# A change to a kernel

A Trainium2 kernel in raw Bass for eight cores. Each change is traced through the code before it is run; then its result is given, and at the end why.

## The inputs

From the reference program:

~~~python
D_MODEL = 1024
BATCH = 8
SEQ = 2048
DEPTH = 1
DEC_BATCH = 128
DEC_SEQ = 1
MIX_WIDTH = 2 * D_MODEL
CONV_CH = MIX_WIDTH // 2
CONV_GROUPS = 16
SHORT_CONV_W = 3
SSM_CH = MIX_WIDTH - CONV_CH
SSM_HEAD_DIM = 64
SSM_HEADS = SSM_CH // SSM_HEAD_DIM
SSM_GROUPS = 2
SSM_STATE = 128
SSM_CONV_W = 4
SSM_CHUNK = 128
XBC_CH = SSM_CH + 2 * SSM_GROUPS * SSM_STATE
IN_COLS = 3 * CONV_CH + SSM_CH + XBC_CH + SSM_HEADS
D_FF = 4 * D_MODEL
ALPHA = (2 * DEPTH) ** 0.25
BETA = (8 * DEPTH) ** -0.25
LN_EPS = 1e-5
RMS_EPS = 1e-5
def setup_inputs(seed: int = 0) -> dict:
    key = jax.random.key(seed)
    ks = jax.random.split(key, 32)
    f32 = jnp.float32
    nrm = lambda k, shape, s: jax.random.normal(k, shape, f32) * s
    dt0 = jnp.exp(jax.random.uniform(ks[20], (DEPTH, SSM_HEADS), f32, np.log(1e-3), np.log(1e-1)))
    return {
        'x_prompt': nrm(ks[0], (BATCH, SEQ, D_MODEL), 1.0),
        'x_sample': nrm(ks[1], (DEC_BATCH, DEC_SEQ, D_MODEL), 1.0),
        'state_conv': nrm(ks[2], (DEPTH, DEC_BATCH, SHORT_CONV_W - 1, CONV_CH), 1.0),
        'state_ssm_conv': nrm(ks[3], (DEPTH, DEC_BATCH, SSM_CONV_W - 1, XBC_CH), 1.0),
        'state_ssm': nrm(ks[4], (DEPTH, DEC_BATCH, SSM_HEADS, SSM_HEAD_DIM, SSM_STATE), 0.1),
        'c_prompt': nrm(ks[5], (BATCH, D_MODEL), 1.0),
        'c_sample': nrm(ks[6], (DEC_BATCH, D_MODEL), 1.0),
        'w_ada': nrm(ks[7], (DEPTH, D_MODEL, 6 * D_MODEL), 0.1 * D_MODEL ** -0.5),
        'b_ada': nrm(ks[8], (DEPTH, 6 * D_MODEL), 0.01),
        'w_in': nrm(ks[9], (DEPTH, D_MODEL, IN_COLS), D_MODEL ** -0.5),
        'conv_w': nrm(ks[10], (DEPTH, SHORT_CONV_W, CONV_CH), SHORT_CONV_W ** -0.5),
        'conv_norm_w': 1.0 + nrm(ks[11], (DEPTH, CONV_CH), 0.02),
        'ssm_conv_w': nrm(ks[12], (DEPTH, SSM_CONV_W, XBC_CH), SSM_CONV_W ** -0.5),
        'ssm_conv_b': nrm(ks[13], (DEPTH, XBC_CH), 0.01),
        'dt_bias': dt0 + jnp.log(-jnp.expm1(-dt0)),
        'a_log': jnp.log(jax.random.uniform(ks[14], (DEPTH, SSM_HEADS), f32, 1.0, 16.0)),
        'd_skip': 1.0 + nrm(ks[15], (DEPTH, SSM_HEADS), 0.02),
        'ssm_norm_w': 1.0 + nrm(ks[16], (DEPTH, SSM_CH), 0.02),
        'w_out': nrm(ks[17], (DEPTH, MIX_WIDTH, D_MODEL), BETA * MIX_WIDTH ** -0.5),
        'ln1_g': 1.0 + nrm(ks[18], (DEPTH, D_MODEL), 0.02),
        'ln1_b': nrm(ks[19], (DEPTH, D_MODEL), 0.01),
        'w_up': nrm(ks[21], (DEPTH, D_MODEL, D_FF), D_MODEL ** -0.5),
        'w_down': nrm(ks[22], (DEPTH, D_FF, D_MODEL), BETA * D_FF ** -0.5),
        'ln2_g': 1.0 + nrm(ks[23], (DEPTH, D_MODEL), 0.02),
        'ln2_b': nrm(ks[24], (DEPTH, D_MODEL), 0.01),
    }
~~~

## The kernel

This version passes the check below. Parts that the changes do not touch are left out, as marked.

~~~python
import numpy as np
from contextlib import ExitStack
import concourse.bass as bass
import concourse.mybir as mybir
from concourse.bass_utils import run_bass_kernel_spmd
F32 = mybir.dt.float32
BF16 = mybir.dt.bfloat16
AF = mybir.ActivationFunctionType
ALU = mybir.AluOpType
AX = mybir.AxisListType
T = 2048
NS = 16
NTOK = T + NS
ALPHA = 2.0 ** 0.25
LN_EPS = 1e-5 / (ALPHA * ALPHA)
RMS_EPS = 1e-5
NSLOT = 5
# ... lines 18 to 20 left out
V_BADA, V_CW, V_CNW, V_SCW, V_SCB = 0, 48, 72, 80, 128
V_L1G, V_L1B, V_L2G, V_L2B = 140, 148, 156, 164
V_DCH, V_ALCH, V_DTBCH, V_SNWCH = 172, 180, 188, 196
# ... lines 24 to 28 left out
def bc(ap, shape):
    return ap.broadcast_to(shape)
def mm(pe, out, pairs):
    last = None
    for i, (l, m) in enumerate(pairs):
        last = pe.matmul(out, lhsT=l, rhs=m, start=(i == 0), stop=(i == len(pairs) - 1))
    return last
def heads(ap):
    return ap.rearrange("p (h x) -> p h x", x=64)
def build_program():
    nc = bass.Bass("TRN2", target_bir_lowering=False)
    din = lambda n, sh: nc.dram_tensor(n, sh, F32, kind="ExternalInput").ap()
    dout = lambda n, sh: nc.dram_tensor(n, sh, F32, kind="ExternalOutput").ap()
    xT_d = din("xT", [4, 128, 4096])
    xsT_d = din("xsT", [128, 8 * NS])
    cT_d = din("cT", [128, 8 * 17])
# ... lines 45 to 50 stand in the diff
    cst_d = din("consts", [128, NC_])
    yT_d = dout("yT", [4, 128, 4096])
    ysT_d = dout("ysT", [128, 8 * NS])
# ... lines 54 to 56 left out
    ncs_d = dout("ncs", [128, 8 * NS * 2])
    nscs_d = dout("nscs", [128, 12 * NS * 3])
    nss_d = dout("nss", [NS, 128, 1024])
    bc_d = nc.dram_tensor("bc_rows", [NS, 512], F32, kind="Internal").ap()
    with ExitStack() as es:
        sem = lambda n: es.enter_context(nc.semaphore(n))
        sb = lambda n, sh, dt=F32: es.enter_context(nc.sbuf_tensor("s_" + n, sh, dt))
# ... lines 64 to 67 left out
        vecs = sb("vecs", [128, NV])
        cst = sb("cst", [128, NC_])
        mod = sb("mod", [128, 48, 17])
        cTf = sb("cTf", [128, 8, 17])
        cTb = sb("cTb", [128, 8, 17], BF16)
# ... lines 73 to 76 left out
        DI = sb("DI", [128, 8, 128], BF16)
# ... lines 78 to 82 left out
        wdt = sb("wdt", [128, 8, 16], BF16)
        A2 = sb("A2", [128, 8])
        B2 = sb("B2", [128, 8])
# ... lines 86 to 88 left out
        stsc = sb("stsc", [128, 12, NS, 3])
# ... lines 90 to 93 left out
        small = sb("small", [128, 64])
        psum = es.enter_context(nc.psum_tensor("pb", [128, 4096], F32))
        psumb = psum.bitcast(BF16)
        pb = [psum[:, i * 512:(i + 1) * 512] for i in range(8)]
# ... lines 98 to 103 left out
        r2f = lambda off, n: R2[:, off:off + n]
        r2b = lambda off, n: R2b[:, 2 * off:2 * off + n]
# ... lines 106 to 108 left out
        ones = cst[:, C_ONES:C_ONES + 128]
        blocks = []
        def addblk(d):
# ... lines 112 to 118 stand in the diff
                B_XBC.append(addblk(D_XBC + n))
            for _ in range(3 if n < 6 else 1):
                B_ADA.append(addblk(D_ADA + len(B_ADA)))
        B_Z = [addblk(D_Z + c) for c in range(4)]
        B_CONV = [[addblk(D_CONV + 3 * kb + g) for g in range(3)] for kb in range(4)]
        B_OUT = {}
        for cb, h in ((1, 1), (2, 0), (2, 1), (3, 0), (3, 1)):
            B_OUT[cb, h] = addblk(D_OUT + 2 * cb + h)
        B_UP, B_DN = [], []
        for q in range(4):
# ... lines 129 to 138 stand in the diff
        d_out = sem("d_out")
        d_wo = [sem(f"d_wo{i}") for i in range(3)]
        d_x = [sem(f"d_x{i}") for i in range(7)]
        c_act, c_dve = sem("c_act"), sem("c_dve")
        mm_ada, modv, u_act, u_dve, us_ok = sem("mm_ada"), sem("modv"), sem("u_act"), sem("u_dve"), sem("us_ok")
        mm_x, mm_xs, ac0, a_tail, tap, halo, silu, xsc, cs_ok, xcs_ok, l_ns, mm_dt, dts_ok = (
            sem(n) for n in ("mm_x", "mm_xs", "ac0", "a_tail", "tap", "halo", "silu", "xsc", "cs_ok", "xcs_ok", "l_ns", "mm_dt", "dts_ok"))
        p_dt, sp_dve, sp_act, p_cum, ac_act, ac_dve, v_a3, p_a3, a_a3 = (
            sem(n) for n in ("p_dt", "sp_dve", "sp_act", "p_cum", "ac_act", "ac_dve", "v_a3", "p_a3", "a_a3"))
        p_xT, p_bT, p_cb, p_row, p_seg, p_y, p_st, p_z, p_ss = (sem(n) for n in ("p_xT", "p_bT", "p_cb", "p_row", "p_seg", "p_y", "p_st", "p_z", "p_ss"))
        a_xt, a_btok, a_E, a_L, a_sbf, a_th, a_sq, a_rs = (sem(n) for n in ("a_xt", "a_btok", "a_E", "a_L", "a_sbf", "a_th", "a_sq", "a_rs"))
        v_xd, v_m, v_sadd, v_z, v_gate, v_fin, v_s0 = (sem(n) for n in ("v_xd", "v_m", "v_sadd", "v_z", "v_gate", "v_fin", "v_s0"))
        l_xw, l_ce, l_dec = sem("l_xw"), sem("l_ce"), sem("l_dec")
        sm_dve, sm_act, p_sT, a_bx, l_sd, v_st, p_zs, zs_ok, p_sn = (sem(n) for n in ("sm_dve", "sm_act", "p_sT", "a_bx", "l_sd", "v_st", "p_zs", "zs_ok", "p_sn"))
        p_g, p_h, p_b, p_q, a_gcs, a_cB, a_sqc, a_rsc, v_pf, v_cA, v_gb, v_ymc, v_cz, l_ncp, l_ncs = (
            sem(n) for n in ("p_g", "p_h", "p_b", "p_q", "a_gcs", "a_cB", "a_sqc", "a_rsc", "v_pf", "v_cA", "v_gb", "v_ymc", "v_cz", "l_ncp", "l_ncs"))
        mm_o, v_xs, v_dns = (sem(n) for n in ("mm_o", "v_xs", "v_dns"))
        LN = [dict((n, sem(f"{n}{j}")) for n in ("v_x", "a_lsq", "p_mean", "p_msq", "v_stat", "a_rstd", "v_ln", "l_ln", "a_ln", "v_sv")) for j in range(2)]
# ... lines 157 to 166 stand in the diff
        late_ada = lambda c: pb[7][:, 320 + (c - 16 - 6 * grp_of(c)) * 17:337 + (c - 16 - 6 * grp_of(c)) * 17]
        xdt = [R1[:, i * 1024:(i + 1) * 1024] for i in range(2)]
        xTb = R1[:, 2048:3072]
# ... lines 170 to 177 left out
        zs = [r2f(4096 + i * 2048, 2048).rearrange("p (k t) -> p k t", t=256) for i in range(2)]
        sel = r2b(8192, 2048)[0:48, :].rearrange("p (h s) -> p h s", s=128)
        nsel = r2b(9216, 2048)[0:48, :].rearrange("p (h s) -> p h s", s=128)
        Mh = [r2b(10240 + i * 1024, 2048).rearrange("p (h s) -> p h s", s=128) for i in range(2)]
        CE = [r2b(12288 + i * 1024, 2048).rearrange("p (h s) -> p h s", s=128) for i in range(2)]
        Sst, Sbf = r2f(14336, 1024), r2b(15360, 1024)
# ... lines 184 to 206 left out
        Xt.append(R2[:, 16384:16512].rearrange("p (k t) -> p k t", t=NS))
        X1 = lambda kd, t0, n: Xt[t0 // 512][:, kd, t0 % 512:t0 % 512 + n]
        wo3 = [r2b(13312 + i * 1024, 2048).rearrange("p (k c) -> p k c", c=256) for i in range(3)]
# ... lines 210 to 217 left out
        ysTr = ysT_d.rearrange("p (k t) -> p k t", t=NS)
        iters = [(kb, cc, i) for kb in range(4) for cc in range(2) for i in range(5)]
        NI = len(iters)
        sample_at = lambda s: 2 * (s // 5) + (s % 5) // 2 if s < NI and s % 5 in (1, 3) else None
# ... lines 222 to 228 stand in the diff
        for n, b in enumerate(B_Z):
            used_up[b] = (p_zs, 1)
        for kb in range(4):
# ... lines 232 to 249 left out
        h_ready = [[q * 40 + 1 + max(g for g, (f, t) in enumerate(up_order(q)) if t == i) for i in range(5)] for q in range(4)]
        wout = lambda cb, h, kk, cc: (wo3[2 * cb + h] if 2 * cb + h < 3 else wslot(B_OUT[cb, h]))[:, kk, cc * 128:(cc + 1) * 128]
        loaded = lambda b: (d_w[b % NSLOT], 16 * (b // NSLOT + 1))
        wslot = lambda b: ring[b % NSLOT]
        col = lambda b, kk, cc: wslot(b)[:, kk, cc * 128:(cc + 1) * 128]
        def load_blocks(pool, b0, b1):
            for b in range(b0, b1):
                if b >= NSLOT:
                    pool.wait_ge(*used_up[b - NSLOT])
                pool.dma_start(out=wslot(b)[:, :, :], in_=blocks[b]).then_inc(d_w[b % NSLOT], 16)
        def pe_program(pe):
            def modulation(blk0, blk1):
                for c in range(2 * blk0, 2 * blk1):
# ... lines 263 to 274 stand in the diff
                if cc == 0 and h == 0:
                    pe.wait_ge(*loaded(b))
                if n >= 3:
                    pe.wait_ge(tap, 3 * (n - 2))
                    pe.wait_ge(a_tail, n - 2)
                for i in (2 * h, 2 * h + 1):
                    if kx == 0:
                        pe.wait_ge(u_act, 4 * (i + 1))
                        pe.wait_ge(u_dve, 4 * (i + 1))
                    last = mm(pe, xps[n % 3][:, (i % 2) * 512:(i % 2 + 1) * 512], [(col(b, kk, cc), Uv[:, kk, i * 512:(i + 1) * 512]) for kk in range(8)])
                last.then_inc(mm_x, 1)
                if n >= 8 and n % 4 == 1:
                    pe.wait_ge(modv, 2 + n // 4 - 1)
                if h == 1:
                    if kx == 0:
                        pe.wait_ge(us_ok, 2)
                    mm(pe, pb[7][:, kx * 16:(kx + 1) * 16], [(col(b, kk, cc), Uv[:, kk, T:NTOK]) for kk in range(8)]).then_inc(mm_xs, 1)
                if n == 4:
                    pe.wait_ge(d_wdt, 16)
# ... lines 294 to 300 stand in the diff
                    mm(pe, pb[6][:, 256:512], [(ones, dta)]).then_inc(p_cum, 1)
# ... lines 302 to 309 stand in the diff
                    for c in range(8):
                        last = pe.transpose(out=pbb[6][0:48, c * 128:(c + 1) * 128], in_=A3[:, q * 8 + c, :], identity=identb[:])
                    last.then_inc(p_a3, 1)
# ... lines 313 to 327 stand in the diff
                for j in range(4):
                    last = pe.matmul(pb[2][:, j * 128:(j + 1) * 128], lhsT=sel[:, 4 * q + j, :], rhs=acs3[:, c * 128:(c + 1) * 128], start=True, stop=True)
                last.then_inc(p_row, 1)
            def segs(c, q):
# ... lines 332 to 335 left out
                for j in range(4):
                    last = pe.matmul(pb[3][:, j * 128:(j + 1) * 128], lhsT=sel[:, 4 * q + j, :], rhs=acs3[:, c * 128:(c + 1) * 128], start=False, stop=(j == 3))
                last.then_inc(p_seg, 1)
            def gate_proj(c, u):
# ... lines 340 to 345 left out
                pe.wait_ge(*loaded(B_Z[ku]))
                for cc in range(2):
                    last = mm(pe, pb[7][:, cc * 256:(cc + 1) * 256], [(col(B_Z[ku], kk, cc), Uv[:, kk, (c // 2) * 256:(c // 2 + 1) * 256]) for kk in range(8)])
                last.then_inc(p_z, 1)
            def state(m, g):
# ... lines 351 to 353 left out
                mm(pe, pb[6][:, :], [(Btok[m % 2][:, g * 128:(g + 1) * 128], xdtw[m % 2][:, g * 512:(g + 1) * 512])]).then_inc(p_st, 1)
            def out_heads(m, g):
# ... lines 356 to 360 left out
                for kx in range(4 * g, 4 * g + 4):
                    cs = slice((kx % 4) * 128, (kx % 4 + 1) * 128)
                    pe.matmul(pb[4 + g][:, cs], lhsT=DI[:, kx, :], rhs=ymix[:, 8 + kx, m * 128:(m + 1) * 128], start=True, stop=False)
                    for h2 in range(2):
                        h = 2 * kx + h2
                        hs, ps = slice(h * 64, (h + 1) * 64), slice(h2 * 64, (h2 + 1) * 64)
                        pe.matmul(pb[4 + g][ps, cs], lhsT=xdt[m % 2][:, hs], rhs=Mh[m % 2][:, h, :], start=False, stop=False)
                        last = pe.matmul(pb[4 + g][ps, cs], lhsT=Sbf[:, hs], rhs=CE[m % 2][:, h, :], start=False, stop=True)
                last.then_inc(p_y, 1)
            for c in range(18):
                m = c - 1
                if c < 16:
# ... lines 373 to 375 left out
                    for kx in range(8):
                        last = pe.transpose(out=pbb[0][:, kx * 128:(kx + 1) * 128], in_=ymix[:, 8 + kx, ts_], identity=identb[:])
                    last.then_inc(p_xT, 1)
                    if c >= 1:
                        pe.wait_ge(v_m, 4 * c)
# ... lines 381 to 386 stand in the diff
                        last = pe.matmul(pb[1][:, g * 128:(g + 1) * 128], lhsT=BCT[:, g, ts_], rhs=BCT[:, 2 + g, ts_], start=True, stop=True)
                    last.then_inc(p_cb, 1)
# ... lines 389 to 397 left out
                if c >= 3 and c % 2 == 1:
# ... lines 399 to 402 left out
                    for g in range(2):
                        last = mm(pe, pb[7][:, g * 256:(g + 1) * 256], [(onesb[:], sqp[:, 4 * g + kk, :]) for kk in range(4)])
                    last.then_inc(p_ss, 1)
# ... lines 406 to 409 left out
                if c == 16:
                    pe.wait_ge(v_z, 32)
                    for k in range(8):
                        last = mm(pe, pb[7][:, k * 16:(k + 1) * 16], [(col(B_Z[k // 2], kk, k % 2), Uv[:, kk, T:NTOK]) for kk in range(8)])
                    last.then_inc(p_zs, 1)
# ... lines 415 to 422 left out
            for k in range(4):
                last = pe.transpose(out=pb[0][0:16, k * 128:(k + 1) * 128], in_=xcs[:, 8 + k, :], identity=ident)
            last.then_inc(p_sT, 1)
            pe.wait_ge(sm_act, 5)
            pe.wait_ge(v_fin, 64)
            for s in range(NI + 2):
                if s < NI:
                    kb, cc, i = iters[s]
# ... lines 431 to 440 left out
                if 0 <= s - 1 < NI:
                    kb, cc, i = iters[s - 1]
# ... lines 443 to 464 left out
            for p, (t0, n) in enumerate(ORDER1):
                for kd in range(8):
                    cb, cc = divmod(kd, 2)
# ... lines 468 to 475 left out
                    if p == 0 and kd == 3:
                        pe.wait_ge(sm_act, 7)
                        for gr in range(2):
                            last = mm(pe, pb[7][:, gr * 16:(gr + 1) * 16], [(onesb[:], sqs[:, 4 * gr + kk, :]) for kk in range(4)])
# ... lines 480 to 486 left out
            for q in range(4):
                for j, (f, t) in enumerate(up_order(q)):
                    b, cc = B_UP[q][f // 2], f % 2
                    t0, n = TILES[t]
                    g = q * 40 + j
                    if cc == 0 and t == 0:
                        pe.wait_ge(*loaded(b))
# ... lines 494 to 503 left out
                    mm(pe, bank_up(q, j)[:, 0:n], [(col(b, kk, cc), Vv[:, kk, t0:t0 + n]) for kk in range(8)]).then_inc(mm_up, 1)
                    if q == 0 and j == 1:
                        ln_stats(LN[0], 4, ORDER1)
                for j, (kd, t0, n) in enumerate(dn_order(q)):
                    b, cc = B_DN[q][kd // 2], kd % 2
                    g = q * 40 + j
                    if cc == 0 and j in (kd * 5, kd):
                        pe.wait_ge(*loaded(b))
# ... lines 512 to 514 left out
                    mm(pe, bank_dn(q, j)[:, 0:n], [(col(b, kk, cc), HQ[:, kk, t0:t0 + n]) for kk in range(8)]).then_inc(mm_dn, 1)
# ... lines 516 to 518 left out
        def act_program(act):
            A = lambda out, in_, func=AF.Copy, **kw: act.activation(out=out, in_=in_, func=func, **kw)
            act.wait_ge(d_cT, 16)
            A(cTb[:], cTf[:]).then_inc(c_act, 1)
# ... lines 523 to 529 left out
            act.wait_ge(modv, 2)
            for i in range(4):
                act.wait_ge(d_xin[i], 16)
                for kk in range(0, 8, 2):
                    A(Uv[:, kk, i * 512:(i + 1) * 512], xin[i][:, kk, :], AF.Identity, scale=mod[:, 8 + kk, 0:1], bias=mod[:, kk, 0:1]).then_inc(u_act, 1)
            def silu_of(n):
# ... lines 536 to 542 stand in the diff
                act.wait_ge(mm_x, n + 1)
                if n >= 3:
# ... lines 545 to 551 stand in the diff
                if n == 8:
                    act.wait_ge(sp_dve, 1)
                    A(spt[1], spt[0], AF.Abs).then_inc(sp_act, 1)
                    act.wait_ge(sp_act, 1)
# ... lines 556 to 578 stand in the diff
                Q = 4 * c + q
                act.wait_ge(p_row, Q + 1)
                if Q >= 2:
# ... lines 582 to 655 left out
            def sample_bx(j):
# ... lines 657 to 660 left out
                for k in range(8):
                    last = A(T1s[:, k * 128:(k + 1) * 128], BCb[j % 2][:, (k // 4) * 128:(k // 4 + 1) * 128], AF.Copy, scale=xdts[:, k, j:j + 1])
                last.then_inc(a_bx, 1)
            act.wait_ge(v_cz, 2)
            for s in range(NI + 2):
                if s < NI:
                    kb, cc, i = iters[s]
# ... lines 668 to 756 left out
        def dve_program(dve):
            def tt(out, in0, in1, op):
                return dve.tensor_tensor(out=out, in0=in0, in1=in1, op=op)
            def ts(out, in0, s1, s2=None, op0=ALU.mult, op1=None):
                if op1 is None:
                    return dve.tensor_scalar(out=out, in0=in0, scalar1=s1, scalar2=None, op0=op0)
                return dve.tensor_scalar(out=out, in0=in0, scalar1=s1, scalar2=s2, op0=op0, op1=op1)
            def stt(out, in0, s, in1, op0=ALU.mult, op1=ALU.add):
                return dve.scalar_tensor_tensor(out=out, in0=in0, scalar=s, in1=in1, op0=op0, op1=op1)
            dve.wait_ge(d_cst, 16)
            dve.wait_ge(d_vecs, 16)
            for kx in range(8):
                last = ts(DI[:, kx, :], ident, vecs[:, V_DCH + kx:V_DCH + kx + 1])
            last.then_inc(c_dve, 1)
            ts(maskb[:], bc(cst[:, C_MGT:C_MGT + 128].unsqueeze(1), [128, 4, 128]), MASKED).then_inc(c_dve, 1)
            dve.wait_ge(c_act, 6)
            ts(aneg[:], aneg[:], -1.0).then_inc(c_dve, 1)
            ts(anegch[:], anegch[:], -1.0).then_inc(c_dve, 1)
# ... lines 775 to 791 stand in the diff
                src = (pb[7][:, 320:320 + (c1 - c0) * 17].rearrange("p (c x) -> p c x", x=17) if grp
                       else pb[5][:, :].rearrange("p (c x) -> p c x", x=32)[:, :, 0:17])
                tt(mod[:, c0:c1, :], src, bc(vecs[:, V_BADA + c0:V_BADA + c1].unsqueeze(2), [128, c1 - c0, 17]), ALU.add).then_inc(modv, 1)
            mod_bias(0)
            dve.wait_ge(modv, 1)
            ts(mod[:, 8:16, :], mod[:, 8:16, :], 1.0, op0=ALU.add).then_inc(modv, 1)
            dve.wait_ge(modv, 2)
            for i in range(4):
                dve.wait_ge(d_xin[i], 16)
                for kk in range(1, 8, 2):
                    ts(Uv[:, kk, i * 512:(i + 1) * 512], xin[i][:, kk, :], mod[:, 8 + kk, 0:1], mod[:, kk, 0:1], ALU.mult, ALU.add).then_inc(u_dve, 1)
                if i == 0:
                    dve.wait_ge(d_xs, 16)
# ... lines 805 to 826 stand in the diff
                    dve.tensor_copy(out=dtr, in_=pb[6][0:16, 256:272]).then_inc(dts_ok, 1)
                if n == 9:
                    dve.wait_ge(sp_act, 3)
                    ts(spt[0], spt[0], 0.0, op0=ALU.max).then_inc(sp_dve, 1)
                    dve.wait_ge(sp_dve, 2)
                    tt(dtall, spt[0], spt[1], ALU.add).then_inc(sp_dve, 1)
# ... lines 833 to 839 stand in the diff
                    dve.tensor_copy(out=A3[:, :, 0:16], in_=d3(acs)).then_inc(v_a3, 1)
                    dve.wait_ge(v_a3, 1)
                    tt(r1, d3(acs), A3[:, :, 0:16], ALU.subtract).then_inc(v_a3, 1)
                    dve.wait_ge(v_a3, 2)
                    dve.tensor_copy(out=A3[:, :, 16:32], in_=r1).then_inc(v_a3, 1)
                    dve.wait_ge(v_a3, 3)
# ... lines 846 to 868 stand in the diff
                for kx in range(kx0, kx0 + 4):
                    stt(ymix[:, 8 + kx, P * 256:(P + 1) * 256], zs[P % 2][:, kx, :], vecs[:, V_SNWCH + kx:V_SNWCH + kx + 1], rstdp[:, kx // 4, :],
                        ALU.mult, ALU.mult).then_inc(v_fin, 1)
            def gate_silu(c, u):
# ... lines 873 to 877 left out
                stt(zs[(c // 2) % 2][:, 2 * ku:2 * ku + 2, :], th, 1.0, pb[7][:, :].rearrange("p (k t) -> p k t", t=256), ALU.add, ALU.mult).then_inc(v_z, 1)
            def weigh(c, q):
# ... lines 880 to 883 left out
                tt(Mh[c % 2][:, 4 * q:4 * q + 4, :], Lq[q % 2], bc(pb[1][:, (q // 2) * 128:(q // 2 + 1) * 128].unsqueeze(1), [128, 4, 128]), ALU.mult).then_inc(v_m, 1)
            def add_state(m, g):
# ... lines 886 to 888 left out
                tt(half, pb[6][:, :], half, ALU.add).then_inc(v_sadd, 1)
# ... lines 890 to 894 left out
            for c in range(20):
# ... lines 896 to 898 left out
                if c < 16:
# ... lines 900 to 902 left out
                    tt(heads(xdt[c % 2]), heads(pbb[0][:, 0:1024]), bc(dtall[:, c * 16:(c + 1) * 16].unsqueeze(2), [128, 16, 64]), ALU.mult).then_inc(v_xd, 1)
# ... lines 904 to 911 left out
                    weigh(c, 2)
                    weigh(c, 3)
# ... lines 914 to 919 stand in the diff
            dve.wait_ge(p_y, 32)
            dve.wait_ge(p_seg, 64)
            dve.wait_ge(l_xw, 16)
            tt(t13, dts[:], bc(vecs[:, V_DTBCH:V_DTBCH + 8].unsqueeze(2), [128, 8, NS]), ALU.add).then_inc(sm_dve, 1)
            dve.wait_ge(sm_act, 3)
            ts(t1s, t1s, 0.0, op0=ALU.max).then_inc(sm_dve, 1)
            dve.wait_ge(sm_dve, 2)
            tt(k2(dtch), t1s, t2s, ALU.add).then_inc(sm_dve, 1)
            dve.wait_ge(sm_dve, 3)
            tt(dAch, dtch, bc(anegch[:, :].unsqueeze(2), [128, 8, NS]), ALU.mult).then_inc(sm_dve, 1)
            tt(xdts, xcs[:, 0:8, :], dtch, ALU.mult).then_inc(sm_dve, 1)
            def sample_state(j):
# ... lines 932 to 934 left out
                tt(Sj, Sj, T1s, ALU.add).then_inc(v_st, 1)
                dve.wait_ge(v_st, 3 * j + 1)
                tt(T1s.rearrange("p (g k n) -> p g k n", g=2, k=4), Sj.rearrange("p (g k n) -> p g k n", g=2, k=4), bc(C.unsqueeze(2), [128, 2, 4, 128]), ALU.mult).then_inc(v_st, 1)
                dve.wait_ge(v_st, 3 * j + 2)
                dve.tensor_reduce(out=ysm[:, :, j], in_=T1s.rearrange("p (k n) -> p k n", n=128), axis=AX.X, op=ALU.add).then_inc(v_st, 1)
# ... lines 940 to 942 left out
            for s in range(NI + 2):
                if s < NI:
                    kb, cc, i = iters[s]
# ... lines 946 to 1068 left out
            tt(Vv[:, :, T:NTOK], dts[:], mod[:, 24:32, 1:17], ALU.add).then_inc(L["v_sv"], 8)
            for q in range(4):
# ... lines 1071 to 1082 left out
                for j, (kd, t0, n) in enumerate(dn_order(q)):
# ... lines 1084 to 1086 left out
                    if n > NS:
                        stt(X, bank_dn(q, j)[:, 0:n], mod[:, 40 + kd, 0:1], X).then_inc(v_res, 1)
                    else:
                        if g >= 40:
                            dve.wait_ge(v_res, (q - 1) * 40 + 5 * kd + 5)
                        tt(dts[:, kd, :], bank_dn(q, j)[:, 0:n], mod[:, 40 + kd, 1:17], ALU.mult).then_inc(v_dns, 1)
                        dve.wait_ge(v_dns, q * 8 + kd + 1)
                        tt(X, X, dts[:, kd, :], ALU.add).then_inc(v_res, 1)
# ... lines 1095 to 1107 left out
            ln_moments(LN[1], 5, ORDER2)
            ln_shift(LN[1], 5, ORDER2)
            dve.wait_ge(LN[1]["v_stat"], 24)
# ... lines 1111 to 1120 stand in the diff
            pool.wait_ge(u_act, 12)
# ... lines 1122 to 1128 stand in the diff
            for c in range(17):
                m = c - 1
                if c >= 1:
                    if m >= 1:
                        pool.wait_ge(a_sbf, 2 * m)
                    pool.tensor_tensor(out=heads(Sst), in0=heads(Sst), in1=bc(dec[:, m * 16:(m + 1) * 16].unsqueeze(2), [128, 16, 64]), op=ALU.mult).then_inc(l_dec, 1)
                if c < 16:
# ... lines 1136 to 1138 left out
                    pool.tensor_tensor(out=heads(xdtw[c % 2]), in0=heads(xTb), in1=bc(wst[:, c * 16:(c + 1) * 16].unsqueeze(2), [128, 16, 64]), op=ALU.mult).then_inc(l_xw, 1)
                    for q in range(4):
# ... lines 1141 to 1143 left out
                        pool.tensor_tensor(out=CE[c % 2][:, 4 * q:4 * q + 4, :], in0=Eq[q % 2],
                                           in1=bc(BCT[:, 2 + q // 2, c * 128:(c + 1) * 128].unsqueeze(1), [128, 4, 128]), op=ALU.mult).then_inc(l_ce, 1)
# ... lines 1146 to 1152 left out
            for kb in range(4):
                for cc in range(2):
                    k = kb * 2 + cc
                    for j in (2 * k, 2 * k + 1):
                        pool.wait_ge(d_st[j % 2], 16 * (j // 2 + 1))
                        pool.tensor_tensor(out=Stb[j % 2], in0=Stb[j % 2], in1=bc(dAch[:, :, j].unsqueeze(2), [128, 8, 128]), op=ALU.mult).then_inc(l_sd, 1)
# ... lines 1159 to 1165 left out
            def ln_adds(L, p, order):
                n = order[p][1]
                pool.wait_ge(L["v_stat"], 4 * p + 4)
                for kk in range(8):
                    xn = lt1[(8 * p + kk) % 4][:, 0:n]
                    pool.wait_ge(L["v_ln"], 8 * p + kk + 1)
                    pool.tensor_tensor(out=xn, in0=xn, in1=lnmr[p % 2][:, 0:n], op=ALU.add).then_inc(L["l_ln"], 1)
            for p in range(4):
                ln_adds(LN[0], p, ORDER1)
            load_blocks(pool, B_UP[0][0], B_DN[0][0] + 1)
            ln_adds(LN[0], 4, ORDER1)
            load_blocks(pool, B_DN[0][1], len(blocks))
            for p in range(6):
                ln_adds(LN[1], p, ORDER2)
        def sp_program(sp):
            tile_kt = lambda d, i: d[i].rearrange("p (k t) -> p k t", t=512)
            sp.dma_start(out=cTf[:], in_=cT_d.rearrange("p (k j) -> p k j", j=17)).then_inc(d_cT, 16)
# ... lines 1183 to 1192 stand in the diff
            sp.wait_ge(l_ns, 1)
            sp.dma_start(out=nscp_d, in_=nscp_sb[:].rearrange("p a b -> p (a b)")).then_inc(d_out, 16)
            sp.dma_start(out=nscs_d, in_=nscs_sb[:].rearrange("p a b c -> p (a b c)")).then_inc(d_out, 16)
# ... lines 1196 to 1203 left out
            sp.wait_ge(cs_ok, 8)
# ... lines 1205 to 1223 left out
            for i in range(3):
                sp.dma_start(out=Xt[i], in_=tile_kt(xT_d, i)).then_inc(d_x[i], 16)
            for i in range(4):
                if i > 0:
                    sp.wait_ge(mm_o, 34 if i < 3 else 36)
                sp.dma_start(out=Xt[3][:, 2 * i:2 * i + 2, :], in_=tile_kt(xT_d, 3)[:, 2 * i:2 * i + 2, :]).then_inc(d_x[3 + i], 16)
# ... lines 1230 to 1251 left out
def kernel(x_prompt, x_sample, state_conv, state_ssm_conv, state_ssm, c_prompt, c_sample,
# ... lines 1253 to 1261 left out
    vecs = np.zeros((128, NV), np.float32)
    vecs[:, V_BADA:V_BADA + 48] = _fm(b_ada, 48)
    for tap in range(3):
        vecs[:, V_CW + tap * 8:V_CW + tap * 8 + 8] = _fm(conv_w[tap], 8)
    vecs[:, V_CNW:V_CNW + 8] = _fm(conv_norm_w, 8)
    for tap in range(4):
# ... lines 1268 to 1280 left out
    consts = np.zeros((128, NC_), np.float32)
    idx = np.arange(128)
    consts[:, C_ID:C_ID + 128] = np.eye(128, dtype=np.float32)
# ... lines 1284 to 1287 left out
    consts[0:48, C_SEL:C_SEL + 16] = np.tile(np.eye(16, dtype=np.float32), (3, 1))
# ... lines 1289 to 1291 left out
    seq += [in_b[g * 4 + kb][None] for kb in range(4) for g in (1, 2, 0)]
    seq += [out_b[h][cb][None] for cb in range(4) for h in range(2)]
# ... lines 1294 to 1299 stand in the diff
    in_maps = []
    for b in range(8):
        js = slice(16 * b, 16 * b + 16)
        stc = state_conv[0, js]
        stsc = state_ssm_conv[0, js]
        in_maps.append({
            "xT": tiles(x_prompt[b].T),
            "xsT": runs(x_sample[js, 0, :].T),
            "cT": runs(np.concatenate([c_prompt[b:b + 1], c_sample[js]], axis=0).T),
# ... lines 1309 to 1315 stand in the diff
        _CACHE["nc"] = build_program()
    res = run_bass_kernel_spmd(_CACHE["nc"], in_maps, core_ids=list(range(8)))
    R = res.results
    y_prompt = np.stack([R[b]["yT"].reshape(4, 128, 8, 512).transpose(0, 3, 2, 1).reshape(2048, 1024) for b in range(8)]).astype(np.float32)
    y_sample = np.concatenate([R[b]["ysT"].reshape(128, 8, 16).transpose(2, 1, 0).reshape(16, 1024) for b in range(8)], axis=0)[:, None, :].astype(np.float32)
    ncp = np.stack([R[b]["ncp"].reshape(128, 8, 2).transpose(2, 1, 0).reshape(2, 1024) for b in range(8)])[None]
    nscp = np.stack([R[b]["nscp"].reshape(128, 12, 3).transpose(2, 1, 0).reshape(3, 1536) for b in range(8)])[None]
    nsp = np.stack([R[b]["nsp"].reshape(128, 16, 64).transpose(1, 2, 0) for b in range(8)])[None]
    ncs = np.concatenate([R[b]["ncs"].reshape(128, 8, 16, 2).transpose(2, 3, 1, 0).reshape(16, 2, 1024) for b in range(8)], axis=0)[None]
    nscs = np.concatenate([R[b]["nscs"].reshape(128, 12, 16, 3).transpose(2, 3, 1, 0).reshape(16, 3, 1536) for b in range(8)], axis=0)[None]
    nss = np.concatenate([R[b]["nss"].reshape(16, 128, 8, 128).transpose(0, 2, 1, 3).reshape(16, 16, 64, 128) for b in range(8)], axis=0)[None]
    c = lambda a: np.ascontiguousarray(a, dtype=np.float32)
    return (c(y_prompt), c(y_sample), c(ncp), c(nscp), c(nsp), c(ncs), c(nscs), c(nss))
~~~

## The check

Each version is built for the chip and then run in the instruction-level simulator with its race detector on. The run must end, and the outputs must be finite and agree with the reference within bounds. A version can fail by a data race, a semaphore race, a deadlock, NaN or inf, wrong values, a read of memory that it has not written, or a refusal by the build. The simulator fills memory that was never written with NaN and refuses most reads of bytes that still belong to an earlier tile.

## Change 1, to the kernel above

~~~diff
--- before.py
+++ after.py
@@ -45,6 +45,7 @@
     stc_d = din("stc", [128, 8 * NS * 2])
     stsc_d = din("stsc", [128, 12 * NS * 3])
     sts_d = din("sts", [NS, 128, 1024])
+    wada_d = din("wada", [4, 128, 4096])
     wblk_d = din("wblk", [86, 128, 2048])
     wdt_d = din("wdt", [128, 128])
     vecs_d = din("vecs", [128, NV])
@@ -112,7 +113,7 @@
             blocks.append(wblk_d[d].rearrange("p (k c) -> p k c", c=256))
             return len(blocks) - 1
         D_ADA, D_XBC, D_Z, D_CONV, D_OUT, D_MLP = 0, 24, 30, 34, 46, 54
-        B_ADA = [addblk(D_ADA + c) for c in range(8)]
+        B_ADA = [None] * 8
         B_XBC = [addblk(D_XBC)]
         for n in range(1, 7):
             if n < 6:
@@ -129,10 +130,11 @@
             B_UP.append([addblk(D_MLP + 8 * q + i) for i in range(4)])
             B_DN.append([addblk(D_MLP + 8 * q + 4 + i) for i in range(4)])
         SEQ = [(kx, h) for h in range(2) for kx in range(4)] + [(kx, h) for kx in range(4, 12) for h in range(2)]
-        LATE = [1 if n >= 5 and n % 4 else 0 for n in range(24)]
+        LATE = [1 if n >= 5 and n % 4 else 0 for n in range(21)] + [2, 2, 0]
         d_vecs, d_cst, d_cT, d_xs, d_stc, d_stsc, d_wdt = (sem("d_" + n) for n in ("vecs", "cst", "cT", "xs", "stc", "stsc", "wdt"))
         d_w = [sem(f"d_w{i}") for i in range(NSLOT)]
         d_xin = [sem(f"d_xin{i}") for i in range(4)]
+        d_ada = [sem(f"d_ada{i}") for i in range(4)]
         d_st = [sem(f"d_st{i}") for i in range(2)]
         d_bc = [sem(f"d_bc{i}") for i in range(3)]
         d_nss = [sem(f"d_nss{i}") for i in range(2)]
@@ -157,10 +159,12 @@
         mm_up, a_rl, v_h, mm_dn, v_res = sem("mm_up"), sem("a_rl"), sem("v_h"), sem("mm_dn"), sem("v_res")
         xin = [x.rearrange("p (k t) -> p k t", t=512) for x in (R1f[:, 0:4096], R1f[:, 4096:8192], r2f(12320, 4096), R1f[:, 12352:16448])]
         ustmp = xcs[:, 0:8, :]
+        ada0 = r2b(0, 16384).rearrange("p (b k c) -> p b k c", k=8, c=256)
         BCT = r2b(0, 4 * T).rearrange("p (k t) -> p k t", t=T)
         xps = [psum[:, i * 1024:(i + 1) * 1024] for i in range(3)]
         xac = [r2f(4096 + i * 1024, 1024) for i in range(3)]
-        cs1, cs2 = (r2f(7680 + i * 192, 192).rearrange("p (k j) -> p k j", j=NS) for i in range(2))
+        cs1, cs2 = (r2f(11300 + i * 192, 192).rearrange("p (k j) -> p k j", j=NS) for i in range(2))
+        seam = lambda kx, d: small[:, 16 + (kx % 2) * 12 + d * 3:16 + (kx % 2) * 12 + d * 3 + d]
         E16 = r2f(10240, 1024)[0:16, :].rearrange("p (h x) -> p h x", x=64)
         dtr = r2f(11264, 16)[0:16, :]
         grp_of = lambda c: min((c - 16) // 6, 4)
@@ -222,7 +226,7 @@
         taps_before = [sum(2 if i < 4 else 3 for (_, _, i) in iters[:s]) for s in range(NI + 1)]
         full_before = [sum(1 for (_, _, i) in iters[:s] if i < 4) for s in range(NI + 1)]
         used_up = {}
-        for n, b in enumerate(B_ADA):
+        for n, b in list(enumerate(B_ADA))[8:]:
             used_up[b] = (mm_ada, n + 1)
         for n, b in enumerate(B_XBC):
             used_up[b] = (mm_xs, 2 * (n + 1))
@@ -263,12 +267,17 @@
                     b, cc = B_ADA[c // 2], c % 2
                     if cc == 0:
                         pe.wait_ge(*loaded(b))
-                    out = pb[5][:, c * 32:c * 32 + 17] if c < 16 else late_ada(c)
-                    last = mm(pe, out, [(col(b, kk, cc), cTb[:, kk, :]) for kk in range(8)])
+                    last = mm(pe, late_ada(c), [(col(b, kk, cc), cTb[:, kk, :]) for kk in range(8)])
                     if cc == 1:
                         last.then_inc(mm_ada, 1)
             pe.wait_ge(c_act, 1)
-            modulation(0, 8)
+            for n in range(8):
+                if n % 2 == 0:
+                    pe.wait_ge(d_ada[n // 2], 16)
+                for cc in range(2):
+                    c = 2 * n + cc
+                    last = mm(pe, pb[5][:, c * 32:c * 32 + 17], [(ada0[:, n, kk, cc * 128:(cc + 1) * 128], cTb[:, kk, :]) for kk in range(8)])
+                last.then_inc(mm_ada, 1)
             late = 8
             for n, (kx, h) in enumerate(SEQ):
                 b, cc = B_XBC[kx // 2], kx % 2
@@ -294,7 +303,7 @@
                     for c in range(16):
                         mm(pe, pb[6][:, c * 16:(c + 1) * 16], [(Uv[:, kk, c * 128:(c + 1) * 128], wdt[:, kk, :]) for kk in range(8)])
                     mm(pe, pb[6][0:16, 256:272], [(wdt[:, kk, :], Uv[:, kk, T:NTOK]) for kk in range(8)]).then_inc(p_dt, 1)
-                if n == 10:
+                if n == 12:
                     pe.wait_ge(ac_dve, 1)
                     pe.wait_ge(dts_ok, 1)
                     mm(pe, pb[6][:, 0:256], [(mle, dta)]).then_inc(p_cum, 1)
@@ -302,8 +311,8 @@
                     for k in range(8):
                         last = pe.matmul(pb[7][:, 192 + k * 16:208 + k * 16], lhsT=E16[:, 2 * k:2 * k + 2, :], rhs=dtr, start=True, stop=True)
                     last.then_inc(mm_dt, 1)
-                if n in (16, 18):
-                    q = (n - 16) // 2
+                if n in (19, 21):
+                    q = (n - 19) // 2
                     pe.wait_ge(v_a3, 5)
                     if q == 1:
                         pe.wait_ge(a_a3, 1)
@@ -313,15 +322,10 @@
                 if LATE[n]:
                     modulation(late, late + LATE[n])
                     late += LATE[n]
-            modulation(late, 24)
             pe.wait_ge(ac_dve, 3)
-            pe.wait_ge(silu, 24)
-            pe.wait_ge(a_tail, 24)
+            pe.wait_ge(silu, 23)
+            pe.wait_ge(a_tail, 23)
             pe.wait_ge(v_s0, 4)
-            pe.wait_ge(modv, 7)
-            pe.wait_ge(a_a3, 2)
-            pe.wait_ge(dts_ok, 2)
-            pe.wait_ge(xsc, 1)
             def rows(c, q):
                 if 4 * c + q >= 1:
                     pe.wait_ge(a_E, 4 * c + q)
@@ -381,6 +385,13 @@
                     for g in range(2):
                         last = pe.transpose(out=pbb[1][:, 512 + g * 128:512 + (g + 1) * 128], in_=BCT[:, g, ts_], identity=identb[:])
                     last.then_inc(p_bT, 1)
+                    if c == 0:
+                        pe.wait_ge(modv, 7)
+                        pe.wait_ge(dts_ok, 2)
+                        pe.wait_ge(xsc, 1)
+                        pe.wait_ge(a_a3, 2)
+                    if c == 7:
+                        pe.wait_ge(silu, 24)
                     gate_proj(c, 0)
                     pe.wait_ge(a_btok, c + 1)
                     for g in range(2):
@@ -536,7 +547,7 @@
                 kx, h = SEQ[n]
                 act.wait_ge(tap, 3 * n + 3)
                 if h == 1:
-                    act.wait_ge(halo, 3 * kx + 3)
+                    act.wait_ge(halo, 6 * kx + 6)
                 out = ymix[:, 8 + kx, h * 1024:(h + 1) * 1024] if kx < 8 else BCT[:, kx - 8, h * 1024:(h + 1) * 1024]
                 A(out, xac[n % 3], AF.Silu, bias=vecs[:, V_SCB + kx:V_SCB + kx + 1]).then_inc(silu, 1)
             for n, (kx, h) in enumerate(SEQ):
@@ -545,7 +556,7 @@
                     act.wait_ge(silu, n - 2)
                 A(xac[n % 3], xps[n % 3], AF.Copy, scale=vecs[:, V_SCW + 36 + kx:V_SCW + 37 + kx]).then_inc(ac0, 1)
                 if h == 0 and kx >= 4:
-                    act.wait_ge(halo, 3 * (kx - 3))
+                    act.wait_ge(halo, 6 * (kx - 3))
                 A(small[:, (kx % 4) * 4:(kx % 4) * 4 + 3] if h == 0 else nscp_sb[:, kx, :], xps[n % 3][:, 1021:1024]).then_inc(a_tail, 1)
                 if n >= 1:
                     silu_of(n - 1)
@@ -556,23 +567,23 @@
                     A(spt[1], spt[1], AF.Exp, scale=-1.0).then_inc(sp_act, 1)
                     act.wait_ge(sp_act, 2)
                     A(spt[1], spt[1], AF.Ln, bias=1.0).then_inc(sp_act, 1)
-                if n == 12:
+                if n == 14:
                     act.wait_ge(p_cum, 2)
                     A(acs, pb[6][:, 0:256]).then_inc(ac_act, 1)
                     A(dec, pb[6][:, 256:512], AF.Exp).then_inc(ac_act, 1)
-                if n == 15:
+                if n == 17:
                     act.wait_ge(ac_dve, 2)
                     A(wst, wst, AF.Exp, scale=-1.0).then_inc(ac_act, 1)
-                if n in (18, 20):
-                    q = (n - 18) // 2
+                if n in (21, 23):
+                    q = (n - 21) // 2
                     act.wait_ge(p_a3, q + 1)
                     A(acs3[:, q * 1024:(q + 1) * 1024], pbb[6][0:48, 0:1024]).then_inc(a_a3, 1)
-            silu_of(23)
             act.wait_ge(mm_xs, 12)
             act.wait_ge(modv, 7)
             A(nscs_sb[:, :, :, 2], pb[7][:, 0:192].rearrange("p (k j) -> p k j", j=NS)).then_inc(xsc, 1)
             act.wait_ge(mm_dt, 1)
             A(dts[:].rearrange("p a b -> p (a b)"), pb[7][:, 192:320]).then_inc(dts_ok, 1)
+            silu_of(23)
             act.wait_ge(cs_ok, 8)
             A(xcs[:], cs1, AF.Silu).then_inc(xcs_ok, 1)
             def exp_rows(c, q):
@@ -775,17 +786,6 @@
             for out, sign in ((sel, 1.0), (nsel, -1.0)):
                 ts(out, bc(cst[0:48, C_SEL:C_SEL + 16].unsqueeze(2), [48, 16, 128]), sign).then_inc(v_s0, 1)
             ts(E16, bc(cst[0:16, C_ID:C_ID + 16].unsqueeze(2), [16, 16, 64]), 1.0).then_inc(c_dve, 1)
-            wb = lambda k: bc(vecs[:, V_SCW + k * 12:V_SCW + k * 12 + 12].unsqueeze(2), [128, 12, NS])
-            dve.wait_ge(d_stsc, 16)
-            tt(cs1, stsc[:, :, :, 0], wb(0), ALU.mult).then_inc(cs_ok, 1)
-            for k in (1, 2):
-                if k == 2:
-                    dve.wait_ge(cs_ok, 3)
-                tt(cs2, stsc[:, :, :, k], wb(k), ALU.mult).then_inc(cs_ok, 1)
-                dve.wait_ge(cs_ok, 2 * k)
-                tt(cs1, cs1, cs2, ALU.add).then_inc(cs_ok, 1)
-            dve.wait_ge(cs_ok, 5)
-            tt(cs1, cs1, bc(vecs[:, V_SCB:V_SCB + 12].unsqueeze(2), [128, 12, NS]), ALU.add).then_inc(cs_ok, 1)
             def mod_bias(grp):
                 dve.wait_ge(mm_ada, (8, 11, 14, 17, 20, 24)[grp])
                 c0, c1 = (0, 16, 22, 28, 34, 40, 48)[grp:grp + 2]
@@ -805,22 +805,28 @@
                     tt(ustmp, xs[:], mod[:, 8:16, 1:17], ALU.mult).then_inc(us_ok, 1)
                     dve.wait_ge(us_ok, 1)
                     tt(Uv[:, :, T:NTOK], ustmp, mod[:, 0:8, 1:17], ALU.add).then_inc(us_ok, 1)
+            wb = lambda k: bc(vecs[:, V_SCW + k * 12:V_SCW + k * 12 + 12].unsqueeze(2), [128, 12, NS])
+            dve.wait_ge(d_stsc, 16)
+            tt(cs1, stsc[:, :, :, 0], wb(0), ALU.mult).then_inc(cs_ok, 1)
+            for k in (1, 2):
+                if k == 2:
+                    dve.wait_ge(cs_ok, 3)
+                tt(cs2, stsc[:, :, :, k], wb(k), ALU.mult).then_inc(cs_ok, 1)
+                dve.wait_ge(cs_ok, 2 * k)
+                tt(cs1, cs1, cs2, ALU.add).then_inc(cs_ok, 1)
+            dve.wait_ge(cs_ok, 5)
+            tt(cs1, cs1, bc(vecs[:, V_SCB:V_SCB + 12].unsqueeze(2), [128, 12, NS]), ALU.add).then_inc(cs_ok, 1)
             d3 = lambda ap: ap.rearrange("p (c h) -> p c h", h=16)
             for n, (kx, h) in enumerate(SEQ):
                 w = lambda k: vecs[:, V_SCW + k * 12 + kx:V_SCW + k * 12 + kx + 1]
                 ac, ps = xac[n % 3], xps[n % 3]
-                if n >= 8 and n % 4 == 0:
-                    mod_bias(n // 4 - 1)
+                if n in (8, 12, 16, 20, 23):
+                    mod_bias(n // 4 - 1 if n < 23 else 5)
                 dve.wait_ge(a_tail, n + 1)
                 for d in (1, 2, 3):
                     if d > 1:
                         dve.wait_ge(tap, 3 * n + d - 1)
                     stt(ac[:, d:1024], ps[:, 0:1024 - d], w(3 - d), ac[:, d:1024]).then_inc(tap, 1)
-                if h == 1:
-                    tail = small[:, (kx % 4) * 4:(kx % 4) * 4 + 3]
-                    for d in (1, 2, 3):
-                        dve.wait_ge(*(tap, 3 * n + 3) if d == 1 else (halo, 3 * kx + d - 1))
-                        stt(ac[:, 0:d], tail[:, 3 - d:3], w(3 - d), ac[:, 0:d]).then_inc(halo, 1)
                 if n == 6:
                     dve.wait_ge(p_dt, 1)
                     tt(d3(spt[0]), d3(pb[6][:, 0:256]), bc(vecs[:, V_DTB:V_DTB + 16].unsqueeze(1), [128, 16, 16]), ALU.add).then_inc(sp_dve, 1)
@@ -833,7 +839,7 @@
                     dve.wait_ge(sp_dve, 3)
                     dve.wait_ge(c_dve, 5)
                     tt(d3(dta), d3(dtall), bc(aneg[:, :].unsqueeze(1), [128, 16, 16]), ALU.mult).then_inc(ac_dve, 1)
-                if n == 13:
+                if n == 15:
                     dve.wait_ge(ac_act, 2)
                     tt(wst, acs, pb[6][:, 256:512], ALU.subtract).then_inc(ac_dve, 1)
                     r1, r2 = d3(spt[0]), d3(spt[1])
@@ -846,23 +852,13 @@
                     tt(r2, r1, A3[:, :, 16:32], ALU.subtract).then_inc(v_a3, 1)
                     dve.wait_ge(v_a3, 4)
                     dve.tensor_copy(out=A3[:, :, 32:48], in_=r2).then_inc(v_a3, 1)
-                if n == 16:
+                if n == 18:
                     dve.wait_ge(ac_act, 3)
                     tt(wst, wst, dtall, ALU.mult).then_inc(ac_dve, 1)
-            mod_bias(5)
             dve.wait_ge(xsc, 1)
             tt(cs2, nscs_sb[:, :, :, 2], wb(3), ALU.mult).then_inc(cs_ok, 1)
             dve.wait_ge(cs_ok, 7)
             tt(cs1, cs1, cs2, ALU.add).then_inc(cs_ok, 1)
-            dve.wait_ge(modv, 7)
-            ts(mod[:, 32:40, :], mod[:, 32:40, :], 1.0, op0=ALU.add).then_inc(modv, 1)
-            ts(mod[:, 16:24, :], mod[:, 16:24, :], 1.0, 1.0 / ALPHA, op0=ALU.add, op1=ALU.mult).then_inc(modv, 1)
-            ts(mod[:, 40:48, :], mod[:, 40:48, :], 1.0, 1.0 / ALPHA, op0=ALU.add, op1=ALU.mult).then_inc(modv, 1)
-            dve.wait_ge(modv, 10)
-            tt(A2[:], vecs[:, V_L1G:V_L1G + 8], mod[:, 32:40, 0], ALU.mult).then_inc(modv, 1)
-            tt(B2[:], vecs[:, V_L1B:V_L1B + 8], mod[:, 32:40, 0], ALU.mult).then_inc(modv, 1)
-            dve.wait_ge(modv, 12)
-            tt(B2[:], B2[:], mod[:, 24:32, 0], ALU.add).then_inc(modv, 1)
             dve.wait_ge(ac_dve, 3)
             def finish(P, kx0):
                 dve.wait_ge(a_rs, 2 * P + 2)
@@ -914,6 +910,15 @@
                 if 1 <= c <= 16:
                     add_state(m, 1)
                     gate(m, 1)
+            dve.wait_ge(modv, 7)
+            ts(mod[:, 32:40, :], mod[:, 32:40, :], 1.0, op0=ALU.add).then_inc(modv, 1)
+            ts(mod[:, 16:24, :], mod[:, 16:24, :], 1.0, 1.0 / ALPHA, op0=ALU.add, op1=ALU.mult).then_inc(modv, 1)
+            ts(mod[:, 40:48, :], mod[:, 40:48, :], 1.0, 1.0 / ALPHA, op0=ALU.add, op1=ALU.mult).then_inc(modv, 1)
+            dve.wait_ge(modv, 10)
+            tt(A2[:], vecs[:, V_L1G:V_L1G + 8], mod[:, 32:40, 0], ALU.mult).then_inc(modv, 1)
+            tt(B2[:], vecs[:, V_L1B:V_L1B + 8], mod[:, 32:40, 0], ALU.mult).then_inc(modv, 1)
+            dve.wait_ge(modv, 12)
+            tt(B2[:], B2[:], mod[:, 24:32, 0], ALU.add).then_inc(modv, 1)
             k2 = lambda ap: ap.rearrange("p k j -> p (k j)")
             t13, t23 = (x.rearrange("p (k j) -> p k j", j=NS) for x in (t1s, t2s))
             dve.wait_ge(v_fin, 64)
@@ -1111,10 +1116,14 @@
             for kk in range(8):
                 ln_scale(LN[1], 5, kk, ORDER2, freed2)
         def pool_program(pool):
-            load_blocks(pool, 0, 5)
+            for i in range(4):
+                pool.dma_start(out=r2b(2048 * i, 4096), in_=wada_d[i]).then_inc(d_ada[i], 16)
             pool.dma_start(out=wdt[:], in_=wdt_d.rearrange("p (k c) -> p k c", c=16)).then_inc(d_wdt, 16)
-            load_blocks(pool, 5, B_XBC[1] + 1)
-            pool.wait_ge(d_xin[2], 16)
+            pool.wait_ge(mm_ada, 8)
+            load_blocks(pool, B_XBC[0], B_XBC[0] + 1)
+            pool.wait_ge(d_xin[1], 16)
+            load_blocks(pool, B_XBC[1], B_XBC[1] + 1)
+            pool.wait_ge(d_xin[3], 16)
             load_blocks(pool, B_XBC[1] + 1, B_XBC[2])
             pool.wait_ge(d_stsc, 16)
             pool.tensor_copy(out=nscs_sb[:, :, :, 0:2], in_=stsc[:, :, :, 1:3]).then_inc(l_ns, 1)
@@ -1122,7 +1131,24 @@
             pool.wait_ge(u_dve, 12)
             pool.memset(Sst, 0.0).then_inc(v_s0, 1)
             pool.memset(Sbf, 0.0).then_inc(v_s0, 1)
-            load_blocks(pool, B_XBC[2], B_Z[3] + 1)
+            nxt = B_XBC[2]
+            for n, (kx, h) in enumerate(SEQ):
+                if h == 1:
+                    ac, tail = xac[n % 3], small[:, (kx % 4) * 4:(kx % 4) * 4 + 3]
+                    pool.wait_ge(a_tail, n + 1)
+                    for d in (1, 2, 3):
+                        if kx >= 2:
+                            pool.wait_ge(halo, 6 * (kx - 1))
+                        pool.tensor_scalar(out=seam(kx, d), in0=tail[:, 3 - d:3], scalar1=vecs[:, V_SCW + (3 - d) * 12 + kx:V_SCW + (3 - d) * 12 + kx + 1],
+                                           scalar2=None, op0=ALU.mult).then_inc(halo, 1)
+                    pool.wait_ge(tap, 3 * n + 3)
+                    for d in (1, 2, 3):
+                        pool.wait_ge(halo, 6 * kx + 2 + d)
+                        pool.tensor_tensor(out=ac[:, 0:d], in0=seam(kx, d), in1=ac[:, 0:d], op=ALU.add).then_inc(halo, 1)
+                if n in (4, 6, 10, 14, 18, 22):
+                    load_blocks(pool, nxt, nxt + (1 if n == 4 else 4))
+                    nxt += 1 if n == 4 else 4
+            assert nxt == B_Z[3] + 1
             nxt = B_Z[3] + 1
             pool.wait_ge(v_s0, 4)
             pool.wait_ge(ac_dve, 3)
@@ -1183,10 +1209,10 @@
             sp.dma_start(out=vecs[:], in_=vecs_d).then_inc(d_vecs, 16)
             sp.dma_start(out=cst[:], in_=cst_d).then_inc(d_cst, 16)
             sp.dma_start(out=xs[:], in_=xsT_d.rearrange("p (k j) -> p k j", j=NS)).then_inc(d_xs, 16)
+            sp.wait_ge(d_ada[2], 16)
+            for i in range(4):
+                sp.dma_start(out=xin[i], in_=tile_kt(xT_d, i)).then_inc(d_xin[i], 16)
             sp.dma_start(out=stsc[:].rearrange("p a b c -> p (a b c)"), in_=stsc_d).then_inc(d_stsc, 16)
-            for i in range(4):
-                sp.wait_ge(*loaded(B_ADA[(3, 5, 6, 7)[i]]))
-                sp.dma_start(out=xin[i], in_=tile_kt(xT_d, i)).then_inc(d_xin[i], 16)
             sp.dma_start(out=stc[:].rearrange("p a b c -> p (a b c)"), in_=stc_d).then_inc(d_stc, 16)
             sp.wait_ge(a_tail, 24)
             sp.wait_ge(xsc, 1)
@@ -1294,6 +1320,7 @@
     for q in range(4):
         seq += [up_b[q * 4:q * 4 + 4], dn_b[q]]
     wblk = np.ascontiguousarray(np.concatenate(seq, axis=0))
+    wada = np.ascontiguousarray(wblk[0:8].reshape(4, 2, 128, 2048).transpose(0, 2, 1, 3).reshape(4, 128, 4096))
     wdt = np.ascontiguousarray(w_in[:, 5632:5648].reshape(8, 128, 16).transpose(1, 0, 2).reshape(128, 128))
     tiles = lambda xT: np.ascontiguousarray(xT.reshape(8, 128, 4, 512).transpose(2, 1, 0, 3).reshape(4, 128, 4096))
     runs = lambda xT: np.ascontiguousarray(xT.reshape(8, 128, -1).transpose(1, 0, 2).reshape(128, -1))
@@ -1309,7 +1336,7 @@
             "stc": np.ascontiguousarray(stc.reshape(16, 2, 8, 128).transpose(3, 2, 0, 1).reshape(128, -1)),
             "stsc": np.ascontiguousarray(stsc.reshape(16, 3, 12, 128).transpose(3, 2, 0, 1).reshape(128, -1)),
             "sts": np.ascontiguousarray(state_ssm[0, js].reshape(16, 8, 128, 128).transpose(0, 2, 1, 3).reshape(16, 128, 1024)),
-            "wblk": wblk, "wdt": wdt,
+            "wada": wada, "wblk": wblk, "wdt": wdt,
             "vecs": vecs, "consts": consts,
         })
     if "nc" not in _CACHE:
~~~

### Trace

1. Hunks in order.
- New DRAM input `wada_d` [4,128,4096].
- `B_ADA` starts as eight `None`s, so block numbers shift down by 8.
- `LATE` ends `[2, 2, 0]`; new semaphores `d_ada`.
- `ada0` covers R2 words 0..8191. `cs1`/`cs2` move to 11300. `seam` is added in `small`.
- `used_up` skips the first eight.
- PE: the first eight modulation blocks read `ada0`. The cumulative block, including the `mm_dt` matmuls, moves from n=10 to n=12. The A3 transposes move from 16/18 to 19/21. The tail modulation is removed. Waits move to c==0 and c==7.
- ACT: steps shift; `silu_of(23)` comes after the `xsc` and `dts` reads.
- DVE: the `cs` products move later. `mod_bias` runs at 8, 12, 16, 20, 23. The halo leaves DVE. The final `mod` arithmetic moves behind the c loop.
- Pool: four `wada` loads, the halo, interleaved block loads.
- SP: `xin` loads wait for `d_ada[2]`.
- Host: `wada` is packed.

2. Packing. `wblk[0:8].reshape(4,2,128,2048).transpose(0,2,1,3)` puts blocks 2i and 2i+1 side by side per partition. The DMA target `r2b(2048*i, 4096)` is bf16 elements 4096i..4096i+4095, which are `ada0` blocks 2i and 2i+1. PE waits `d_ada[n // 2]` at even n. The load casts F32 to BF16 from the GpSimd queue, the queue the Trainium skill's DMA page allows for casts. This agrees.

3. Does `ada0` meet another writer? Words 0..8191 hold, among others, `BCT` (0..4095) and `xac` (4096..7167). ACT first writes `xac` after `mm_x` 1, which follows the eight modulation blocks on PE. `cs1`/`cs2` now occupy 11300..11683, past `dtr` (11264..11279) and below `xin[2]` (12320). They lie in `Mh[1]` (11264..12287), first written at c=1, long after ACT reads `cs1`. Lines 170 to 177 are left out, so other names there cannot be checked.

4. Block numbers: XBC0=0, XBC1=1, ADA8-10=2-4, XBC2=5, ADA11-13=6-8, XBC3=9, ADA14-16=10-12, XBC4=13, ADA17-19=14-16, XBC5=17, ADA20-23=18-21, Z=22-25. Pool loads 5 at n=4, then four each at 6, 10, 14, 18, 22, ending at 26, so the assert holds.

5. Can Pool block PE for ever?
- At n=4, block 5 needs `mm_xs` 2, given at PE n=5, which needs only `tap` 9 and `a_tail` 3.
- At n=10, blocks 10-13 need `mm_xs` 6 and `mm_ada` 12..14, met by PE n=11. That needs `tap` 27 and `a_tail` 9, not the later halos.
- At n=18, blocks 18-21 need `mm_xs` 10 and `mm_ada` 18..20, met at PE n=19, whose own ADA19 (block 16) was loaded at n=14.
- At n=22, PE n=23 suffices, and XBC5 was loaded at n=14.
No cycle appears in the printed waits.

6. Halo. Pool makes three seam products (`halo` 6kx+1..6kx+3), waits `tap` 3n+3, and each add waits 6kx+2+d. ACT waits 6kx+6 before the SiLU. Seams occupy columns 19, 22-23, 25-27 and the same plus 12, clear of tails 0..15. Reuse two kx later waits `halo` 6(kx-1), all of kx-2. The sum matches the old `stt`.

7. Late modulation: LATE gives three at n=5-7, 9-11, 13-15, 17-19, then two at 21 and two at 22, reaching 24. `mm_ada` is 11 after n=7, 14 after n=11, 17 after 15, 20 after 19, 24 after 22. The DVE waits match. The A3 steps line up too: PE n=21 issues `mm_x` 22 before waiting `a_a3` 1, and ACT n=21 can supply it.

8. Who touches PSUM bank 7? PE writes `pb[7][:, kx*16...]` when h==1, `late_ada` at 320.., and `mm_dt` at 192..319. DVE `mod_bias` reads 320... PE's guard is `if n >= 8 and n % 4 == 1: pe.wait_ge(modv, 2 + n // 4 - 1)`, placed before the h==1 write. LATE is zero where n%4==0, leaving PE off bank 7 while DVE reads a group. For group 1, DVE n=8 reads after `mm_ada` 11; PE n=8 writes no bank 7, and PE n=9 waits `modv` 3 first. That closes.

9. Does `mm_dt` still fall outside those windows? Its loop is inside the block now headed `if n == 12:`. DVE at n=12 runs `mod_bias(2)`, which waits `mm_ada` 14, given at PE n=11, and reads `pb[7][:, 320:422]`. PE at n=12 passes `tap` 30 and `a_tail` 10, does the x matmuls, waits `ac_dve` 1 and `dts_ok` 1, and writes `pb[7][:, 192:320]`. `dts_ok` 1 and `ac_dve` 1 come from DVE work that feeds `p_cum`, before DVE's n=12 read; neither follows that read. The wait for `modv` 4 comes only at PE n=13. In the other direction, DVE's read waits only `mm_ada` 14 and `a_tail` up to 12, none of which follows `mm_dt`. So a PE write and a DVE read of bank 7, same quadrants, are unordered. The columns are disjoint, but the Trainium skill's PSUM page says disjoint columns of one bank and quadrant still collide. At the old n=10, `modv` 3 had been awaited at n=9 and group 2 was read at DVE n=12, after `mm_ada` 14 from PE n=11, so both directions were ordered.

10. A second place: `mod_bias(5)` now runs at DVE n=23 after `mm_ada` 24 (PE n=22). PE n=23 has kx=11, h=1 and writes `pb[7][:, 176:192]`. 23%4 is 3, so no `modv` wait stands there, and `modv` 7 is awaited only at c==0. PE's waits at n=23 (`tap` 63, `a_tail` 21) precede the DVE read, and DVE's read waits nothing from PE n=23. This pair is unordered too, where the removed tail form read after all x matmuls and PE then waited `modv` 7.

11. ACT's read of `pb[7][:, 0:192]` waits `mm_xs` 12 and `modv` 7, so that one is closed. `gate_proj` at c==0 follows `modv` 7, `dts_ok` 2 and `xsc` 1. `silu` 23 covers all chunks before c=8: the missing piece is `BCT[:, 3, 1024:2048]`, and `silu` 24 is awaited at c==7. Banks 0 to 3 are freed by `silu` 23 and `a_tail` 23.

12. Weighing: data, loading order and halo hold. Steps 9 and 10 leave PE writes and DVE reads of bank 7 without an ordering semaphore; step 9 comes first. On a favourable schedule the accesses might miss each other in time, yet nothing orders them. The forecast is a data race, as a PSUM bank conflict on bank 7 between `mm_dt` and `mod_bias(2)`.

Verdict before the run: it fails with a data race (chance of passing: 14 in 100).

### Result

The version failed with a data race.

~~~text
PsumBankConflict: PSUM bank conflict (core 0): DVE READ(pb) and the earlier PE WRITE(pb) both use PSUM bank 7, partitions 0-31, and nothing orders them: the earlier instruction is PE instruction #626 and engine DVE is only synchronized with PE instructions through #600.
Prior Instruction I-719 :  PE Matmult out=[dt.float32@pb_set+3888:[[4096, 128], [1, 16]]] in=[dt.float32@s_R2_set+11264:[[16512, 16], [1, 16]], dt.float32@s_R2_set+11136:[[16512, 16], [1, 128]]] start_tensor_calc=True stop_tensor_calc=True tile_size=(32, 128) tile_position=(0, 0)  update:S[mm_dt]++1
Current Instruction I-11859 : DVE TensorTensor out=[dt.float32@s_mod_set+374:[[816, 128], [1, 102]]] in=[dt.float32@pb_set+3904:[[4096, 128], [1, 102]], dt.float32@s_vecs_set+22:[[252, 128], [1, 6], [0, 17]]] op=AluOpType.add  update:S[modv]++1
~~~

## Trying a fix

Step 9 found this fault: I-719 is the `mm_dt` matmul at PE n=12, I-11859 is `mod_bias(2)` reading from `pb[7]` column 320 with `modv` 3 and PE #600 already behind. PE needs `modv` 4 before that write; step 10's sibling needs `modv` 7 at n=23.

~~~diff
--- before.py
+++ after.py
@@ -295,4 +295,6 @@
                 if n >= 8 and n % 4 == 1:
                     pe.wait_ge(modv, 2 + n // 4 - 1)
+                if n == 23:
+                    pe.wait_ge(modv, 7)
                 if h == 1:
                     if kx == 0:
@@ -305,4 +307,5 @@
                     mm(pe, pb[6][0:16, 256:272], [(wdt[:, kk, :], Uv[:, kk, T:NTOK]) for kk in range(8)]).then_inc(p_dt, 1)
                 if n == 12:
+                    pe.wait_ge(modv, 4)
                     pe.wait_ge(ac_dve, 1)
                     pe.wait_ge(dts_ok, 1)
~~~

Both reads now finish before PE writes bank 7 again. Neither wait closes a cycle: `modv` 4 needs `mm_ada` 14 from PE n=11 and `a_tail` 12, while `modv` 7 needs `mm_ada` 24 from n=22 and `a_tail` 23. The x matmuls are issued first. Later `modv` counts follow in order. The remaining risk is a second fault in left-out lines, such as another name overlapping `cs1`, `ada0` or `seam`. Chance of passing: 82 in 100.

The patched version passed the check.

The version with both waits passed in the simulator; it was not run on a chip. The patch cures the fault and keeps every part of the change. The wait `pe.wait_ge(modv, 4)` also holds the two `p_cum` matmuls, which write bank 6 and need no such wait. The `modv` 7 wait at n=23 mends step 10's pair. No run tested that hunk alone, so the pass does not prove its need.

## Why change 1 failed

The rule is step 9's: two engines on one bank and quadrant must be ordered, and disjoint columns do not help. Before the change, `mm_dt` at n=10 lay between PE's wait for `modv` 3 at n=9 and `mm_ada` 14 from n=11. The group 5 read came after the x matmuls, and PE then waited `modv` 7.

A run on a chip could go wrong (not tried): by the Trainium skill's PSUM page, two engines at once on one bank and quadrant collide even at disjoint columns, with error 1004 and mostly wrong read data.

The trace in hindsight. The forecast was right. Step 9 decided it, naming the pair the message prints. One clause of step 9 is wrong: `dts_ok` 1 comes from the copy into `dtr`, which feeds `mm_dt` and not `p_cum`. It still precedes the n=12 read on DVE, so the step's conclusion holds.

Recounted: Pool's load counter ends this loop at 26, and `mm_ada` runs 11, 14, 17, 20, 24.

The failing run settles step 9 only. Step 10's second pair, the `pb[7][:, 176:192]` write at n=23 against `mod_bias(5)`, was not reported. The code supports it, and the patched version waits for `modv` 7 before that write, so it does not have the pair.

The passing run also clears, for the simulator, the halo and loading-order checks, and the overlaps that step 3 left open with lines 170 to 177 unseen.

To carry over. When matmuls, or another engine's accesses to PSUM, move along a software-pipelined loop, list every bank and quadrant that they touch. Check that each access to these by another engine, read or write, is ordered before or after the moved one, even at disjoint columns.
